# Filler matmuls on the tensor engine around the layer-norm, routing and slot-counting waits

A Trainium2 kernel in raw Bass, reviewed for correctness before it was run.

## The reference

~~~python
import math
import jax, jax.numpy as jnp
from jax import lax
import numpy as np
D_MODEL = 1024
BATCH = 1
SEQ = 256
DEPTH = 2
HEAD_DIM = 64
GLA_WIDTH = D_MODEL // 4
GLA_HEADS = GLA_WIDTH // HEAD_DIM
GLA_GATE_RANK = 16
GLA_GATE_TAU = 16.0
GLA_CHUNK = 16
SSD_WIDTH = D_MODEL // 2
SSD_HEADS = SSD_WIDTH // HEAD_DIM
SSD_GROUPS = 2
SSD_HEADS_PER_GROUP = SSD_HEADS // SSD_GROUPS
SSD_STATE = 64
SSD_CONV = 4
SSD_CHUNK = 64
SSD_XBC = SSD_WIDTH + 2 * SSD_GROUPS * SSD_STATE
RWKV_WIDTH = D_MODEL // 4
RWKV_HEADS = RWKV_WIDTH // HEAD_DIM
RWKV_DECAY_RANK = 64
RWKV_A_RANK = 64
RWKV_GATE_RANK = 128
RWKV_GN_EPS = 64e-5
MIX_WIDTH = GLA_WIDTH + SSD_WIDTH + RWKV_WIDTH
GLA_SPLITS = (GLA_WIDTH, GLA_WIDTH, GLA_WIDTH, GLA_WIDTH, GLA_GATE_RANK)
SSD_SPLITS = (SSD_WIDTH, SSD_XBC, SSD_HEADS)
RWKV_SPLITS = (RWKV_WIDTH, RWKV_WIDTH, RWKV_WIDTH, RWKV_DECAY_RANK, RWKV_A_RANK, RWKV_GATE_RANK)
GLA_COLS = sum(GLA_SPLITS)
SSD_COLS = sum(SSD_SPLITS)
RWKV_COLS = sum(RWKV_SPLITS)
N_IN = GLA_COLS + SSD_COLS + RWKV_COLS
N_EXPERTS = 16
N_EXPERT_GROUPS = 4
EXPERTS_PER_GROUP = N_EXPERTS // N_EXPERT_GROUPS
TOP_K = 2
EXPERT_FF = D_MODEL // 2
DEEPNORM_ALPHA = (2 * DEPTH) ** 0.25
DEEPNORM_BETA = (8 * DEPTH) ** -0.25
LN_EPS = 1e-5
kernel_name = "hymba_style_gla_ssd_rwkv7_grouped_moe_deepnorm"
def _offsets(sizes):
    out, acc = [], 0
    for s in sizes[:-1]:
        acc += s
        out.append(acc)
    return out
def layer_norm(x, g, b, eps=LN_EPS):
    xf = x.astype(jnp.float32)
    mu = jnp.mean(xf, axis=-1, keepdims=True)
    var = jnp.mean(jnp.square(xf - mu), axis=-1, keepdims=True)
    return ((xf - mu) * lax.rsqrt(var + eps) * g + b).astype(x.dtype)
def rms_norm(x, g, eps=LN_EPS):
    xf = x.astype(jnp.float32)
    return xf * lax.rsqrt(jnp.mean(jnp.square(xf), axis=-1, keepdims=True) + eps) * g
def token_shift(x):
    return jnp.pad(x, ((0, 0), (1, 0), (0, 0)))[:, :-1]
def causal_depthwise_conv(x, w, b):
    k_w, ch = w.shape
    y = lax.conv_general_dilated(x, w.astype(x.dtype)[:, None, :], window_strides=(1,),
                                 padding=[(k_w - 1, 0)], dimension_numbers=('NWC', 'WIO', 'NWC'),
                                 feature_group_count=ch)
    return y + b
def scan_chunk_states(d_state, decay):
    def step(s, inp):
        d, dec = inp
        return dec * s + d, s
    s0 = jnp.zeros_like(d_state[:, 0])
    _, s_in = lax.scan(step, s0, (jnp.moveaxis(d_state, 1, 0), jnp.moveaxis(decay, 1, 0)))
    return jnp.moveaxis(s_in, 0, 1)
def gla_mixer(q, k, v, g, a_lr, w_alpha, b_alpha, norm_g):
    f32 = jnp.float32
    bsz, seq, _ = q.shape
    n_chunks = seq // GLA_CHUNK
    shape = (bsz, n_chunks, GLA_CHUNK, GLA_HEADS, HEAD_DIM)
    log_a = jax.nn.log_sigmoid((a_lr @ w_alpha + b_alpha).astype(f32)) / GLA_GATE_TAU
    qc = q.astype(f32).reshape(shape) * HEAD_DIM ** -0.5
    kc = k.astype(f32).reshape(shape)
    vc = v.astype(f32).reshape(shape)
    cum = jnp.cumsum(log_a.reshape(shape), axis=2)
    causal = jnp.tril(jnp.ones((GLA_CHUNK, GLA_CHUNK), dtype=bool))[:, :, None, None]
    decay = jnp.exp(jnp.where(causal, cum[:, :, :, None] - cum[:, :, None, :], -jnp.inf))
    scores = jnp.einsum('bcthk,bcshk,bctshk->bchts', qc, kc, decay)
    o = jnp.einsum('bchts,bcshv->bcthv', scores, vc)
    cum_last = cum[:, :, -1]
    d_state = jnp.einsum('bcshk,bcshv->bchkv', kc * jnp.exp(cum_last[:, :, None] - cum), vc)
    s_in = scan_chunk_states(d_state, jnp.exp(cum_last)[..., None])
    o = o + jnp.einsum('bcthk,bchkv->bcthv', qc * jnp.exp(cum), s_in)
    o = rms_norm(o.reshape(bsz, seq, GLA_HEADS, HEAD_DIM), norm_g) * \
        jax.nn.silu(g.astype(f32).reshape(bsz, seq, GLA_HEADS, HEAD_DIM))
    return o.reshape(bsz, seq, GLA_WIDTH)
def ssd_mixer(z, xbc, dt_raw, conv_w, conv_b, dt_bias, a_log, d_skip, norm_g):
    f32 = jnp.float32
    bsz, seq, _ = z.shape
    n_chunks = seq // SSD_CHUNK
    G, E, P, M = SSD_GROUPS, SSD_HEADS_PER_GROUP, HEAD_DIM, SSD_STATE
    xbc = jax.nn.silu(causal_depthwise_conv(xbc, conv_w, conv_b).astype(f32))
    xs, bm, cm = jnp.split(xbc, [SSD_WIDTH, SSD_WIDTH + G * M], axis=-1)
    xs = xs.reshape(bsz, n_chunks, SSD_CHUNK, G, E, P)
    bm = bm.reshape(bsz, n_chunks, SSD_CHUNK, G, M)
    cm = cm.reshape(bsz, n_chunks, SSD_CHUNK, G, M)
    dt = jax.nn.softplus(dt_raw.astype(f32) + dt_bias).reshape(bsz, n_chunks, SSD_CHUNK, G, E)
    da = dt * (-jnp.exp(a_log.astype(f32))).reshape(G, E)
    cs = jnp.cumsum(da, axis=2)
    xdt = xs * dt[..., None]
    causal = jnp.tril(jnp.ones((SSD_CHUNK, SSD_CHUNK), dtype=bool))[:, :, None, None]
    seg = jnp.exp(jnp.where(causal, cs[:, :, :, None] - cs[:, :, None, :], -jnp.inf))
    cb = jnp.einsum('bctgm,bcsgm->bctsg', cm, bm)
    y = jnp.einsum('bctsg,bctsge,bcsgep->bctgep', cb, seg, xdt)
    cs_last = cs[:, :, -1]
    d_state = jnp.einsum('bcsgm,bcsge,bcsgep->bcgepm', bm, jnp.exp(cs_last[:, :, None] - cs), xdt)
    s_in = scan_chunk_states(d_state, jnp.exp(cs_last)[..., None, None])
    y = y + jnp.einsum('bctgm,bctge,bcgepm->bctgep', cm, jnp.exp(cs), s_in)
    y = y + d_skip.astype(f32).reshape(G, E, 1) * xs
    y = y.reshape(bsz, seq, SSD_WIDTH) * jax.nn.silu(z.astype(f32))
    y = rms_norm(y.reshape(bsz, seq, G, SSD_WIDTH // G), norm_g.reshape(G, SSD_WIDTH // G))
    return y.reshape(bsz, seq, SSD_WIDTH)
def rwkv7_mixer(cols, mu, w0, w2, a0, a2, g2, k_k, k_a, r_k, ln_g, ln_b):
    f32 = jnp.float32
    bsz, seq, _ = cols.shape
    H, N = RWKV_HEADS, HEAD_DIM
    cols = cols.astype(f32)
    cols = cols + (token_shift(cols) - cols) * mu
    r, k, v, w_lr, a_lr, g_lr = jnp.split(cols, _offsets(RWKV_SPLITS), axis=-1)
    w = -jax.nn.softplus(-(w0 + jnp.tanh(w_lr) @ w2)) - 0.5
    decay = jnp.exp(-jnp.exp(w.astype(f32)))
    a = jax.nn.sigmoid(a0 + a_lr @ a2)
    g = jax.nn.sigmoid(g_lr) @ g2
    heads = lambda t: t.astype(f32).reshape(bsz, seq, H, N)
    kk = heads(k * k_k)
    kk = kk / jnp.maximum(jnp.linalg.norm(kk, axis=-1, keepdims=True), 1e-12)
    k = heads(k * (1.0 + (a - 1.0) * k_a))
    r, v, decay, a = heads(r), heads(v), heads(decay), heads(a)
    def step(s, inp):
        r_t, w_t, k_t, v_t, kk_t, a_t = inp
        sa = jnp.einsum('bhvk,bhk->bhv', s, -kk_t)
        s = s * w_t[:, :, None, :] + sa[..., None] * (kk_t * a_t)[:, :, None, :] + v_t[..., None] * k_t[:, :, None, :]
        return s, jnp.einsum('bhvk,bhk->bhv', s, r_t)
    tm = lambda t: jnp.moveaxis(t, 1, 0)
    s0 = jnp.zeros((bsz, H, N, N), f32)
    _, y = lax.scan(step, s0, (tm(r), tm(decay), tm(k), tm(v), tm(kk), tm(a)))
    y = jnp.moveaxis(y, 0, 1)
    y = layer_norm(y, ln_g.reshape(H, N), ln_b.reshape(H, N), eps=RWKV_GN_EPS)
    y = y + jnp.sum(r * k * r_k, axis=-1, keepdims=True) * v
    return y.reshape(bsz, seq, RWKV_WIDTH) * g
def grouped_moe(x, router_w, router_b, w_gate, w_up, w_down):
    f32 = jnp.float32
    bsz, seq, dm = x.shape
    h = x.reshape(-1, dm)
    scores = jax.nn.sigmoid((h @ router_w).astype(f32))
    sel = (scores + router_b).reshape(-1, N_EXPERT_GROUPS, EXPERTS_PER_GROUP)
    group_score = jnp.sum(lax.top_k(sel, 2)[0], axis=-1)
    best_group = jnp.argmax(group_score, axis=-1)
    in_group = jax.nn.one_hot(best_group, N_EXPERT_GROUPS, dtype=f32)[..., None] > 0
    masked = jnp.where(in_group, sel, -jnp.inf).reshape(-1, N_EXPERTS)
    _, top_idx = lax.top_k(masked, TOP_K)
    top_w = jnp.take_along_axis(scores, top_idx, axis=-1)
    top_w = top_w / jnp.sum(top_w, axis=-1, keepdims=True)
    gate = jnp.sum(jax.nn.one_hot(top_idx, N_EXPERTS, dtype=f32) * top_w[..., None], axis=1)
    gate = gate.astype(h.dtype)
    out = jnp.zeros_like(h)
    for e in range(N_EXPERTS):
        he = jax.nn.silu(h @ w_gate[e]) * (h @ w_up[e])
        out = out + gate[:, e:e + 1] * (he @ w_down[e])
    return out.reshape(bsz, seq, dm)
def setup_inputs(seed: int = 0) -> dict:
    key = jax.random.key(seed)
    ks = iter(jax.random.split(key, 48))
    f32 = jnp.float32
    L = DEPTH
    nrm = lambda shape, scale: jax.random.normal(next(ks), shape, f32) * scale
    uni = lambda shape, lo, hi: jax.random.uniform(next(ks), shape, f32, lo, hi)
    ones_n = lambda shape: 1.0 + nrm(shape, 0.02)
    dt0 = jnp.exp(uni((L, SSD_HEADS), math.log(1e-3), math.log(1e-1)))
    ramp = (jnp.arange(RWKV_WIDTH, dtype=f32) / (RWKV_WIDTH - 1)) ** 0.85
    return {
        "x": nrm((BATCH, SEQ, D_MODEL), 1.0),
        "w_in": nrm((L, D_MODEL, N_IN), D_MODEL ** -0.5),
        "gla_w_alpha": nrm((L, GLA_GATE_RANK, GLA_WIDTH), GLA_GATE_RANK ** -0.5),
        "gla_b_alpha": nrm((L, GLA_WIDTH), 0.1),
        "gla_norm_g": ones_n((L, HEAD_DIM)),
        "ssd_conv_w": nrm((L, SSD_CONV, SSD_XBC), SSD_CONV ** -0.5),
        "ssd_conv_b": nrm((L, SSD_XBC), 0.02),
        "ssd_dt_bias": dt0 + jnp.log(-jnp.expm1(-dt0)),
        "ssd_A_log": jnp.log(uni((L, SSD_HEADS), 1.0, 16.0)),
        "ssd_D": ones_n((L, SSD_HEADS)),
        "ssd_norm_g": ones_n((L, SSD_WIDTH)),
        "rwkv_mu": uni((L, RWKV_COLS), 0.0, 1.0),
        "rwkv_w0": -6.0 + 5.0 * ramp + nrm((L, RWKV_WIDTH), 0.1),
        "rwkv_w2": nrm((L, RWKV_DECAY_RANK, RWKV_WIDTH), 0.1),
        "rwkv_a0": nrm((L, RWKV_WIDTH), 0.1),
        "rwkv_a2": nrm((L, RWKV_A_RANK, RWKV_WIDTH), 0.1),
        "rwkv_g2": nrm((L, RWKV_GATE_RANK, RWKV_WIDTH), RWKV_GATE_RANK ** -0.5),
        "rwkv_k_k": 0.85 + nrm((L, RWKV_WIDTH), 0.02),
        "rwkv_k_a": ones_n((L, RWKV_WIDTH)),
        "rwkv_r_k": nrm((L, RWKV_HEADS, HEAD_DIM), 0.1),
        "rwkv_ln_g": ones_n((L, RWKV_WIDTH)),
        "rwkv_ln_b": nrm((L, RWKV_WIDTH), 0.02),
        "w_out": nrm((L, MIX_WIDTH, D_MODEL), MIX_WIDTH ** -0.5 * DEEPNORM_BETA),
        "ln1_g": ones_n((L, D_MODEL)),
        "ln1_b": nrm((L, D_MODEL), 0.02),
        "router_w": nrm((D_MODEL, N_EXPERTS), D_MODEL ** -0.5),
        "router_b": nrm((N_EXPERTS,), 0.01),
        "exp_w_gate": nrm((L, N_EXPERTS, D_MODEL, EXPERT_FF), D_MODEL ** -0.5),
        "exp_w_up": nrm((L, N_EXPERTS, D_MODEL, EXPERT_FF), D_MODEL ** -0.5),
        "exp_w_down": nrm((L, N_EXPERTS, EXPERT_FF, D_MODEL), EXPERT_FF ** -0.5 * DEEPNORM_BETA),
        "ln2_g": ones_n((L, D_MODEL)),
        "ln2_b": nrm((L, D_MODEL), 0.02),
    }
def reference(x, w_in, gla_w_alpha, gla_b_alpha, gla_norm_g, ssd_conv_w, ssd_conv_b, ssd_dt_bias,
              ssd_A_log, ssd_D, ssd_norm_g, rwkv_mu, rwkv_w0, rwkv_w2, rwkv_a0, rwkv_a2, rwkv_g2,
              rwkv_k_k, rwkv_k_a, rwkv_r_k, rwkv_ln_g, rwkv_ln_b, w_out, ln1_g, ln1_b, router_w,
              router_b, exp_w_gate, exp_w_up, exp_w_down, ln2_g, ln2_b):
    for l in range(DEPTH):
        proj = x @ w_in[l]
        gla_cols, ssd_cols, rwkv_cols = jnp.split(proj, [GLA_COLS, GLA_COLS + SSD_COLS], axis=-1)
        gq, gk, gv, gg, ga = jnp.split(gla_cols, _offsets(GLA_SPLITS), axis=-1)
        sz, sxbc, sdt = jnp.split(ssd_cols, _offsets(SSD_SPLITS), axis=-1)
        o_gla = gla_mixer(gq, gk, gv, gg, ga, gla_w_alpha[l], gla_b_alpha[l], gla_norm_g[l])
        o_ssd = ssd_mixer(sz, sxbc, sdt, ssd_conv_w[l], ssd_conv_b[l], ssd_dt_bias[l], ssd_A_log[l],
                          ssd_D[l], ssd_norm_g[l])
        o_rwkv = rwkv7_mixer(rwkv_cols, rwkv_mu[l], rwkv_w0[l], rwkv_w2[l], rwkv_a0[l], rwkv_a2[l],
                             rwkv_g2[l], rwkv_k_k[l], rwkv_k_a[l], rwkv_r_k[l], rwkv_ln_g[l], rwkv_ln_b[l])
        heads_out = jnp.concatenate([o_gla.astype(x.dtype), o_ssd.astype(x.dtype), o_rwkv.astype(x.dtype)], axis=-1)
        x = layer_norm(DEEPNORM_ALPHA * x + heads_out @ w_out[l], ln1_g[l], ln1_b[l])
        ffn = grouped_moe(x, router_w, router_b, exp_w_gate[l], exp_w_up[l], exp_w_down[l])
        x = layer_norm(DEEPNORM_ALPHA * x + ffn, ln2_g[l], ln2_b[l])
    return x
_drawn_inputs = setup_inputs
def setup_inputs(seed=0):
    import zlib
    import numpy as np
    out = dict(_drawn_inputs(seed))
    spreads = {}
    factors = {'ssd_norm_g': 2.948,
     'rwkv_a0': 8.0,
     'rwkv_k_k': 2.935,
     'rwkv_ln_g': 3.982,
     'rwkv_ln_b': 2.967}
    for name, (base, spread) in spreads.items():
        noise = np.random.default_rng([zlib.crc32(name.encode()), seed]).standard_normal(out[name].shape)
        drawn = base * np.exp(spread * noise) if base else spread * noise
        out[name] = __import__('jax').numpy.asarray(drawn.astype(out[name].dtype))
    for name, factor in factors.items():
        out[name] = (out[name] * factor).astype(out[name].dtype)
    return out
~~~

## The kernel before

This version passed the check below.

Parts that the change does not touch are left out, as marked.

~~~python
from contextlib import ExitStack
import concourse.bass as bass
import numpy as np
from concourse import mybir
ALU = mybir.AluOpType
ACT = mybir.ActivationFunctionType
AX = mybir.AxisListType
F32 = mybir.dt.float32
P = 128
HALF = 64
def hybrid_trunk(nc: bass.Bass, t: dict, out: bass.AP):
    L, D, N_IN = t["w_in"].shape
    S = t["x"].shape[1]
    TT = S // P
    KD = D // P
    NE = t["exp_w_gate"].shape[1]
    FF = t["exp_w_gate"].shape[3]
    FB = FF // P
    GW = t["gla_w_alpha"].shape[2]
    RANK = t["gla_w_alpha"].shape[1]
    SW = t["ssd_norm_g"].shape[1]
    SH = t["ssd_D"].shape[1]
    RW = t["rwkv_w0"].shape[1]
    HD = t["gla_norm_g"].shape[1]
    NH = GW // HD
    XBC = t["ssd_conv_w"].shape[2]
    TAPS = t["ssd_conv_w"].shape[1]
    XB = XBC // P
    NG = 4
    EPG = NE // NG
    CH = 64
    NC = S // CH
    ALPHA = float((2 * L) ** 0.25)
    EPS = 1e-5
    GN_EPS = 64e-5
    BCOL = 512
# ... lines 37 to 41 left out
    NSLOT = 8
    MORE = 4
    SL = 64
    ROUNDS = S // SL
    GU = 8
    def w_in_cols(l, c, n):
        return t["w_in"][l, :, c:c + n].rearrange("(p k) n -> p k n", k=KD)
    def blocks(l):
        b = [("rw0", [(w_in_cols(l, o_rw, BCOL), 0)]),
# ... lines 51 to 62 left out
    def expert_loads(l):
        def gate_up(e):
            for h in range(2):
                for kind in ("gate", "up"):
                    src = t[f"exp_w_{kind}"][l, e].rearrange("(p k) f -> p k f", k=KD)
                    yield f"{kind}{e}", h, [(halved(src, h), 0)]
        def down(e):
# ... lines 70 to 105 left out
    with ExitStack() as ctx:
        def sb(name, shape, dt=F32):
            return ctx.enter_context(nc.sbuf_tensor(name, shape, dt))
        class Signal:
            def __init__(self, name, per=1):
                self.sem, self.per, self.given = ctx.enter_context(nc.semaphore(name)), per, 0
            def __call__(self, l, n=None):
                return self.sem, l * self.per + (self.per if n is None else n)
        class Chain:
            def __init__(self, name):
                self.sem, self.n = ctx.enter_context(nc.semaphore(name)), 0
# ... lines 117 to 121 left out
        bank = [ctx.enter_context(nc.psum_tensor(f"bank{i}", [P, 512], F32)) for i in range(8)]
        ring = sb("ring", [P, NSLOT, 4, BCOL])
        x_tm = sb("x_rows", [P, TT, D])
        x_cm = sb("x_cm", [P, KD, S])
        ident = sb("ident", [P, P])
        ident2 = sb("ident2", [P, HD])
        head_ones = sb("head_ones", [P, P])
# ... lines 129 to 142 left out
        alpha_w = sb("alpha_w", [RANK, L, GW])
        rout_w = sb("rout_w", [P, KD, NE])
        rout_b = sb("rout_b", [P, NE])
        ln_vec = sb("ln_vec", [P, 2, D])
# ... lines 147 to 167 left out
        def mx(name, shape):
            return mixers.enter_context(nc.sbuf_tensor(name, shape, F32))
# ... lines 170 to 209 left out
        x_lo = sb("x_lo", [P, TT, D], F32R)
        xg = [sb(f"xg{i}", [P, KD, GU * SL]) for i in range(2)]
        pick = sb("pick", [P, TT, GU * SL], F32R)
        pos_t = sb("pos_t", [NE, S], F32R)
        pos_rows = sb("pos_rows", [P, NE, S], mybir.dt.bfloat16)
        pick_t = sb("pick_t", [P, S], F32R)
        gu = x_cm[:, 0:2].rearrange("p k s -> p (k s)")
        act_g = x_cm[:, 2].rearrange("p (b s) -> p b s", b=FB)
        he = x_cm[:, 3].rearrange("p (b s) -> p b s", b=FB)
        y_hi = sb("y_hi", [P, BCOL], F32R)
        y_lo = sb("y_lo", [P, BCOL], F32R)
        slot_full = [ctx.enter_context(nc.semaphore(f"slot_full{i}")) for i in range(NSLOT + MORE)]
        x_loaded = ctx.enter_context(nc.semaphore("x_loaded"))
        rows_loaded = ctx.enter_context(nc.semaphore("rows_loaded"))
        small_loaded = ctx.enter_context(nc.semaphore("small_loaded"))
        ln_loaded = Signal("ln_loaded", 2 * 32)
        gn_loaded = Signal("gn_loaded", 32)
        stored = ctx.enter_context(nc.semaphore("stored"))
        masks_done = ctx.enter_context(nc.semaphore("masks_done"))
        s_small = ctx.enter_context(nc.semaphore("s_small"))
        rows_zero = ctx.enter_context(nc.semaphore("rows_zero"))
        pool_step = ctx.enter_context(nc.semaphore("pool_step"))
        vec_turned = ctx.enter_context(nc.semaphore("vec_turned"))
        vec_ready = ctx.enter_context(nc.semaphore("vec_ready"))
        SIG = {}
        STEPS = dict(t_gather=1, t_gcol=1 / GU, t_turn=1, t_scat=1,
                     v_pick=1 / GU, v_gcol=1 / GU, v_gu=1, v_he=1, v_pick_t=1, v_ylo=1,
                     s_xg=1, s_silu=1, s_yhi=1)
        BOTH = ("t_wgu", "t_wd", "t_pos", "t_prow", "s_pos", "s_prow", "v_prow")
# ... lines 239 to 280 left out
        V, A, T, G = nc.vector, nc.scalar, nc.tensor, nc.gpsimd
        block = ctx.enter_context(nc.Block())
        CROWD = SL + 0.5
# ... lines 284 to 310 left out
        def experts_t(pe, l, rounds):
            N, st = NE * rounds, Steps(l, rounds)
            at, mark = st.at, st.mark
            def gather(k, g, out_):
                for j in range(TT):
                    for x in (x_hi, x_lo):
                        m = T.matmul(out_[:], x[:, j, k::KD], pick[:, j, :],
                                     start=(j == 0 and x is x_hi), stop=(j == TT - 1 and x is x_lo))
                mark(m, "t_gather")
# ... lines 320 to 347 left out
            def turn(n):
# ... lines 349 to 351 left out
                for fb in range(FB):
                    m = T.transpose(b_turn[:, tile_(fb)], gu[:, fb::FB], ident[:])
                mark(m, "t_turn")
            def down(n):
# ... lines 356 to 395 left out
            pe.wait_ge(*at("v_pick", 1))
            for k in range(KD):
                if k >= 4:
                    pe.wait_ge(*at("s_xg", k - 3))
                gather(k, 0, bank[k % 4])
            slot_gates(0)
            for j in range(TT):
                m = T.transpose(b_turn[0:NE, tile_(j)], pos[:, j, :], ident[:])
            inc(m, "t_pos")
            for n in range(N):
# ... lines 406 to 435 left out
        def experts_s(act, l, rounds):
# ... lines 437 to 451 left out
            def row_copies(part):
# ... lines 453 to 456 left out
                inc(ins, "s_prow")
            for k in range(KD):
                x_take(k, bank[k % 4])
            act.wait_ge(*done("t_pos", l))
# ... lines 461 to 575 left out
                        flat = src.rearrange("l (b p) -> (l b) p", p=P)
                    sp.dma_start(vec_rows[at:at + L * per, :], flat).then_inc(rows_loaded, 16)
            for n, (l, name, h, parts) in enumerate(loads):
                if n == 2:
                    load_rows()
                slot = slot_of[n]
                if before[n] is not None:
                    sp.wait_ge(*done(*last_use(*loads[before[n]][:3])))
                if slot >= NSLOT and (before[n] is None or loads[before[n]][0] < l):
                    sp.wait_ge(*done("s_xhi", l))
                for src, c in parts:
                    dst = slot_ap(slot)
                    if c is None:
                        dst = dst.rearrange("p (b x) n -> p b (x n)", b=2)
                    else:
                        dst = dst[:, :, c:c + src.shape[2]]
                    sp.dma_start(dst, src).then_inc(slot_full[slot], 16)
            sp.wait_ge(*done("v_x2", L - 1))
            for j in range(TT):
                sp.dma_start(out[0, tile_(j), :], x_tm[:, j, :]).then_inc(stored, 16)
            sp.wait_ge(stored, 16 * TT)
        @block.gpsimd
        def _(pool):
            n = 0
            def step(ins):
                nonlocal n
                ins.then_inc(pool_step, 1)
                n += 1
                pool.wait_ge(pool_step, n)
            def keep(ap, base, pattern, mult, op=ALU.is_ge):
                step(G.affine_select(out=ap, in_=ap, compare_op=op, fill=0.0, base=base, pattern=pattern,
                                     channel_multiplier=mult))
            G.memset(vec_rows[:], 0.0).then_inc(rows_zero, 1)
            step(G.memset(ident[:], 1.0))
            keep(ident[:], 0, [[-1, P]], 1)
            keep(ident[:], 0, [[1, P]], -1)
            step(G.memset(place[:], 1.0))
            for i, sign in enumerate((1, -1)):
                keep(place[:, i].rearrange("p (a b) -> p a b", a=EPG), -1, [[sign, EPG], [-sign, EPG]], 0)
            for m in (ident2, head_ones, tri_incl, tri_after, tri_before, all_ones, chunk_mask, level_mask, level0_tm,
                      scan_reset):
                one = 0.0 if m is level_mask else 1.0
                step(G.memset(m[:], one))
            for h in range(2):
                keep(ident2[HALF * h:HALF * h + HALF, :], 0, [[-1, HD]], 1)
                keep(ident2[HALF * h:HALF * h + HALF, :], 0, [[1, HD]], -1)
            halves2 = head_ones[:].rearrange("p (b c) -> p b c", b=2)
            keep(halves2, 0, [[-HALF, 2], [0, HALF]], 1)
            keep(halves2, HALF - 1, [[HALF, 2], [0, HALF]], -1)
            step(G.tensor_copy(ident_r[:], ident[:]))
            keep(tri_incl[:], 0, [[1, P]], -1)
            keep(tri_after[:], -1, [[-1, P]], 1)
            keep(tri_before[:], -1, [[1, P]], -1)
            step(G.iota(slot_row[:], [[1, S]], base=0, channel_multiplier=0, allow_small_or_imprecise_dtypes=True))
            for h in range(2):
                step(G.iota(slot_col[SL * h:SL * h + SL, :], [[SL, ROUNDS]], base=0, channel_multiplier=1,
                            allow_small_or_imprecise_dtypes=True))
            step(G.memset(g_col[0:SL], 1.0))
            for i in range(2):
                m = chunk_mask[:, i, :].rearrange("p (b c) -> p b c", b=2)
                keep(m, 0, [[-CH, 2], [0, CH]], 1)
                keep(m, i - 1, [[CH, 2], [1, CH]], -1)
            for j in range(6):
                m, nb = 2 ** j, P // 2 ** (j + 1)
                v = level_mask[:, j, :].rearrange("p (b h i) -> p b h i", h=2, i=m)[:, :, 1, :]
                step(G.memset(v, 1.0))
                keep(v, 0, [[-2 * m, nb], [0, m]], 1)
                keep(v, m - 1, [[2 * m, nb], [0, m]], -1)
            v = level0_tm[:].rearrange("p (b h) -> p b h", h=2)
            step(G.memset(v[:, :, 1], 0.0))
            keep(v[:, :, 0], -1, [[-2, P // 2]], 1)
            keep(v[:, :, 0], 1, [[2, P // 2]], -1)
            step(G.memset(scan_reset[:].rearrange("p (c i) -> p c i", i=CH)[:, :, 0], 0.0))
            for ap, value in ((ln_shift, 15 * float(np.log(2.0))), (eps_ln, EPS), (eps_gn, GN_EPS)):
                step(G.memset(ap[:], value))
            G.memset(unit_gain[:], 1.0).then_inc(masks_done, 1)
            for l in range(L):
                if l:
                    pool.wait_ge(*done("v_x2", l - 1))
                for which in range(2):
                    if which:
                        pool.wait_ge(*done("v_x1", l))
                    for i, name in enumerate(("ln1_g", "ln1_b") if which == 0 else ("ln2_g", "ln2_b")):
                        pool.dma_start(ln_vec[:, i, :], t[name][l].partition_broadcast(P)).then_inc(ln_loaded.sem, 16)
                    if which == 0:
                        for i, name in enumerate(("rwkv_ln_g", "rwkv_ln_b")):
                            pool.dma_start(gn_vec[:, i, :], t[name][l].partition_broadcast(P)) \
                                .then_inc(gn_loaded.sem, 16)
        @block.tensor
        def _(pe):
            def weights(l, name):
                a = index[l, name, 0]
                for q in (a, a + 1):
                    pe.wait_ge(slot_full[slot_of[q]], landed[q])
                return ring[:, slot_of[a]:slot_of[a] + 2].rearrange("p h k n -> p (h k) n")
            rows_chain = Chain("t_rows")
            def rows_done(m):
                rows_chain.add(m)
                rows_chain.join(pe)
            def turn_tile(j, name):
                for i in range(4):
                    for k in (2 * i, 2 * i + 1):
                        m = T.transpose(bank[i][:, (k % 2) * S + P * j:(k % 2) * S + P * j + P], x_tm[:, j, k::KD], ident[:])
                    if name == "t_x1" or j == TT - 1:
                        inc(m, name)
            def turn_x(l):
                for j in range(TT):
                    if l:
                        pe.wait_ge(*done("v_x2", l - 1, j + 1))
                    turn_tile(j, "t_x")
            def project(l, i):
                if i < 2:
                    pass
                elif i - 2 < 8:
                    pe.wait_ge(*done("v_proj", l, i - 1))
                else:
                    pe.wait_ge(*done(("s_qk", "s_qk", "s_vg", "v_gnvar")[i - 10], l, (1, 2, 1, 1)[i - 10]))
                dst = bank[i % 2 if i < 13 else 5]
                name = ("rw0", "rw0", "rw1", "rw1", "xbc0", "xbc0", "xbc1", "xbc1", "qk", "qk", "vg", "vg", "z", "z")[i]
                w = weights(l, name)
                def cm(out_, c, n):
                    for k in range(KD):
                        m = T.matmul(out_, w[:, k, c:c + n], x_cm[:, k, :], start=(k == 0), stop=(k == KD - 1))
                    return m
                def tm(out_, j, c, n):
                    for k in range(KD):
                        m = T.matmul(out_, x_cm[:, k, tile_(j)], w[:, k, c:c + n], start=(k == 0), stop=(k == KD - 1))
                    return m
                if i == 7:
                    c = XBC - BCOL
                    cm(dst[0:RANK, 0:S], c + SH, RANK)
                    for j in range(TT):
                        m = tm(dst[:, S + SH * j:S + SH * j + SH], j, c, SH)
                elif i < 10:
                    for b in range(2):
                        m = cm(dst[:, b * S:b * S + S], (2 * (i % 2) + b) * P if i != 6 else b * P, P)
                else:
                    m = tm(dst[:], i % 2, 0, BCOL)
                inc(m, "t_proj")
            for l in range(L):
                def proj(i):
                    project(l, i)
                if l == 0:
                    pe.wait_ge(x_loaded, 16 * TT)
                    pe.wait_ge(pool_step, 3)
                    turn_x(0)
                pe.wait_ge(*done("s_x", l))
                for i in range(4):
                    proj(i)
                    if l == 0 and i == 0:
                        pe.wait_ge(rows_loaded, 16 * (len(rows) + 1))
                        T.transpose(bank[4][:, 0:P], vec_rows[:], ident[:]).then_inc(vec_turned, 1)
                if l == 0:
                    pe.wait_ge(masks_done, 1)
                    pe.wait_ge(small_loaded, 16 * (6 + 3 * L))
                proj(4)
                pe.wait_ge(*done("v_gates", l, 1))
                for b in range(2):
                    m = T.matmul(bank[2][:, b * S:b * S + S], lr_w[0:HALF, l, b * P:b * P + P],
                                 fac[3][0:HALF, 0, :], start=True, stop=True)
                inc(m, "t_lowrank")
                for b in range(2):
                    m = T.matmul(bank[3][:, b * S:b * S + S], lr_w[HALF:P, l, b * P:b * P + P],
                                 rwc[HALF:P, 6, :], start=True, stop=True)
                inc(m, "t_lowrank")
                pe.wait_ge(*done("v_gates", l, 2))
                for j in range(TT):
                    m = T.matmul(bank[4][:, j * RW:j * RW + RW], fac[3][:, 1, tile_(j)], g2_w[:, l, :],
                                 start=True, stop=True)
                inc(m, "t_lowrank")
                pe.wait_ge(*done("s_sq", l))
                inc(T.matmul(bank[5][:], head_ones[:], fac[2], start=True, stop=True), "t_lowrank")
                for i in (5, 6, 7):
                    proj(i)
                proj(8)
                pe.wait_ge(*done("v_ssmax", l))
                pe.wait_ge(*done("v_proj", l, 8))
                for b in range(2):
                    m = T.matmul(bank[5][:, b * S:b * S + S], alpha_w[:, l, b * P:b * P + P], alr[:],
                                 start=True, stop=True)
                inc(m, "t_glaz")
                for j in range(TT):
                    for b in range(2):
                        m = T.transpose(bank[6][:, j * RW + b * P:j * RW + b * P + P], rwc[:, 4 + b, tile_(j)], ident[:])
                inc(m, "t_turned")
                pe.wait_ge(*done("v_bonus", l))
                pe.wait_ge(*done("s_g", l))
                for j in range(TT):
                    for b in range(2):
                        m = T.matmul(bank[4][:, j * NH + 2 * b:j * NH + 2 * b + 2], fac[0][:, b, tile_(j)],
                                     head_ones[:, 0:P:HALF], start=True, stop=True)
                inc(m, "t_turned")
                for src, dst, ready in ((ar_cm[:, :, 0, :], bank[7], "v_ratio"), (k_cm, bank[3], "v_kcm"),
                                        (b_cm, bank[2], "v_bcm")):
                    pe.wait_ge(*done(ready, l))
                    for j in range(TT):
                        for b in range(2):
                            m = T.transpose(dst[:, j * RW + b * P:j * RW + b * P + P], src[:, b, tile_(j)], ident[:])
                    inc(m, "t_turned")
                proj(9)
# ... lines 776 to 904 left out
                for j in range(TT):
                    for b in range(4):
                        m = T.transpose(bank[j][:, tile_(b)], xbc[:, b, tile_(j)], ident[:])
                    inc(m, "t_ssd_tm")
                inc(T.transpose(bank[2][:, 0:P], xbc[:, 4, tile_(0)], ident[:]), "t_ssd_tm")
                pe.wait_ge(*done("v_da", l))
                T.matmul(bank[2][:, 2 * P:2 * P + SH], tri_after[:], da[:, 0, :], start=True, stop=True)
# ... lines 912 to 925 left out
                    for i in range(4):
                        m = T.matmul(dst[:, tile_(i)], seg_in(q, i), tri_incl[:], start=True, stop=True)
                    inc(m, "t_seg")
                proj(13)
                for j in range(TT):
                    pe.wait_ge(*done("v_w", l, 2 * j + 2))
                    pe.wait_ge(*done("s_xs", l, j + 1))
                    pe.wait_ge(*done("v_xdt", l, j + 1))
                    for h in range(SH):
                        m = T.matmul(bank[j][:, h * HD:h * HD + HD], seg_w(2 * j + h // 4, h % 4),
                                     xdt(j)[:, h * HD:h * HD + HD], start=True, stop=True)
                    inc(m, "t_yssd")
                pe.wait_ge(*done("v_xw", l))
                pe.wait_ge(*done("s_xs", l, 3))
                pe.wait_ge(*done("s_edge", l))
                for g in range(2):
                    ps = slice(HALF * g, HALF * g + HALF)
                    m = T.matmul(bank[2][ps, 0:4 * HD], b_tm[:, ps], xw[:, 4 * HD * g:4 * HD * g + 4 * HD],
                                 start=True, stop=True)
                inc(m, "t_sssd")
                pe.wait_ge(*done("v_sssd", l))
                pe.wait_ge(*done("s_seg", l, 2))
                for g in range(2):
                    ps = slice(HALF * g, HALF * g + HALF)
                    m = T.matmul(bank[6][:, 4 * HD * g:4 * HD * g + 4 * HD], xbc[ps, 5, tile_(1)], st_ssd[ps, :],
                                 start=True, stop=True)
                    if g == 0:
                        rows_done(m)
                inc(m, "t_yssd")
                pe.wait_ge(*done("v_gqk", l))
                pe.wait_ge(*done("v_w", l))
                for j in range(TT):
                    for b in range(2):
                        m = T.transpose(bank[3][:, j * GW + b * P:j * GW + b * P + P], gla_k[:, b, tile_(j)], ident[:])
                inc(m, "t_gkt")
                pe.wait_ge(*done("s_seg", l))
                for par in range(2):
                    for j in range(TT):
                        for h in (par, par + 2):
                            ps, b = halves(h)
                            m = T.matmul(bank[(4, 7)[j]][:, tile_(h)], gla_k[ps, b, tile_(j)], gla_q[ps, b, tile_(j)],
                                         start=True, stop=True)
                        if par:
                            inc(m, "t_gsc")
                    if not par:
                        rows_done(m)
                pe.wait_ge(*done("s_gln", l))
                for c in range(NC - 1):
                    pc, j = halves(c)
                    for h in range(NH):
                        ps, b = halves(h)
                        hs = slice(h * HD, h * HD + HD)
                        m = T.matmul(bank[2][ps, (c * 2 + b) * HD:(c * 2 + b) * HD + HD], gla_kt[pc, j, hs],
                                     gla_vg[pc, j, hs], start=True, stop=True)
                    if c < NC - 2:
                        rows_done(m)
                inc(m, "t_sgla")
                pe.wait_ge(*done("s_z", l))
                for j in range(TT):
                    pe.wait_ge(*done("v_gsc", l, j + 1))
                    for h in range(NH):
                        hs = slice(h * HD, h * HD + HD)
                        T.matmul(bank[5][:, j * GW + h * HD:j * GW + h * HD + HD], gsc(j, h), gla_vg[:, j, hs],
                                 start=(j == 0 and h == 0), stop=False, skip_group_check=True)
                pe.wait_ge(*done("v_sgla", l))
                from_state(gla_q, st_gla, "t_ygla")
                def heads_cm(i):
                    for b in (2 * i, 2 * i + 1):
                        for j in range(TT):
                            m = T.transpose(bank[i][:, (b % 2) * S + P * j:(b % 2) * S + P * j + P],
                                            heads[:, j, b * P:b * P + P], ident[:])
                    inc(m, "t_cat")
                def mix(j, hf, part):
                    w = weights(l, f"out{hf}")
                    for b in part:
                        m = T.matmul(bank[4 + 2 * hf + j][:], x_cm[:, b, tile_(j)], w[:, b, :], start=(b == 2),
                                     stop=(b == 1))
                    if b == 1:
                        inc(m, "t_mix")
                pe.wait_ge(*done("v_heads", l, 1))
                heads_cm(3)
                pe.wait_ge(*done("v_heads", l, 2))
                heads_cm(1)
                heads_cm(2)
                pe.wait_ge(*done("s_cat", l, 6))
                mix(0, 0, range(2, KD))
                pe.wait_ge(*done("v_heads", l, 3))
                heads_cm(0)
                mix(0, 1, range(2, KD))
                pe.wait_ge(*done("s_cat", l, 8))
                mix(0, 0, range(2))
                mix(0, 1, range(2))
                for hf in range(2):
                    mix(1, hf, [*range(2, KD), 0, 1])
                for j in range(TT):
                    pe.wait_ge(*done("v_x1", l, j + 1))
                    turn_tile(j, "t_x1")
                    pe.wait_ge(*done("s_x1", l, 4 * j + 4))
                    for k in range(KD):
                        m = T.matmul(bank[4][:, j * NE:j * NE + NE], x_cm[:, k, tile_(j)], rout_w[:, k, :],
                                     start=(k == 0), stop=(k == KD - 1))
                inc(m, "t_route")
                pe.wait_ge(*done("v_sel", l))
                sel = rt[:, 3]
                T.matmul(bank[5][:, 0:NE], tri_before[:], sel[:, 0], start=True, stop=True)
                T.matmul(bank[5][:, NE:2 * NE], tri_before[:], sel[:, 1], start=True, stop=False)
                T.matmul(bank[5][:, NE:2 * NE], all_ones[:], sel[:, 0], start=False, stop=True)
                T.matmul(bank[5][:, 2 * NE:3 * NE], all_ones[:], sel[:, 0], start=True, stop=False)
                inc(T.matmul(bank[5][:, 2 * NE:3 * NE], all_ones[:], sel[:, 1], start=False, stop=True), "t_slots")
                two_ways(pe, l, lambda rounds: experts_t(pe, l, rounds))
                if l < L - 1:
                    turn_x(l + 1)
        E_HALF = float(np.exp(-0.5))
        def conv_taps(l, i):
            for b in range(2):
                blk = 2 * (i - 4) + b
                for tap in range(TAPS - 1):
                    s = TAPS - 1 - tap
                    yield (xbc[:, blk, s:], bank[i % 2][:, b * S:b * S + S - s], vcol("ssd_conv_w", l, tap * XB + blk))
        @block.vector
        def _(dve):
            c = Chain("v_chain")
            def do(ins):
                c.add(ins)
                c.join(dve)
            def recip1(ap, plus=True):
                do(V.tensor_scalar(ap, ap, 1.0, None, ALU.add))
                return V.reciprocal(ap, ap)
            dve.wait_ge(vec_turned, 1)
            c.add(V.tensor_copy(vec[:], bank[4][:, 0:n_rows]))
            dve.wait_ge(small_loaded, 16 * (6 + 3 * L))
            c.join(dve)
            for dst, name, sc_, off in ((om_mu, "rwkv_mu", -1.0, 1.0), (om_ka, "rwkv_k_a", -1.0, 1.0),
                                        (neg_w0, "rwkv_w0", -1.0, 0.0), (neg_a0, "rwkv_a0", -1.0, 0.0)):
                at, per = rows[name]
                c.add(V.tensor_scalar(dst[:], vec[:, at:at + L * per], sc_, off, ALU.mult, ALU.add))
            c.join(dve)
            dve.wait_ge(s_small, 1)
            V.tensor_scalar(ssd_small[:, 1], ssd_small[:, 1], -1.0, None, ALU.mult).then_inc(vec_ready, 1)
            dve.wait_ge(vec_ready, 1)
            def cat(p):
                return p.rearrange("p b s -> p (b s)")
            def anchors(cum, an):
                v = cum.rearrange("p b (c i) -> p b c i", i=CH)
                do(V.tensor_copy(an[:, :, 0, :], v[:, :, :, CH // 2 - 1]))
                do(V.tensor_tensor(an[:, :, 1, :], v[:, :, :, CH - 1], an[:, :, 0, :], ALU.subtract))
                c.add(V.tensor_tensor(an[:, :, 2, 0:NC - 1], an[:, :, 1, 0:NC - 1], an[:, :, 0, 1:NC], ALU.add))
                do(V.tensor_copy(an[:, :, 2, NC - 1:NC], an[:, :, 1, NC - 1:NC]))
            def minus_anchor(out_, cum, an):
                for b in range(2):
                    i = V.tensor_tensor(out_[:, b].rearrange("p (c i) -> p c i", i=CH),
                                        cum[:, b].rearrange("p (c i) -> p c i", i=CH),
                                        wide(an[:, b, 0, :], CH), ALU.subtract)
                    if b == 0:
                        c.add(i)
                return i
            def low_part_of(l, j):
                dve.wait_ge(*done("s_xhi", l, j + 1))
                inc(V.tensor_tensor(x_lo[:, j], x_tm[:, j], x_hi[:, j].bitcast(F32), ALU.subtract), "v_xlo")
            def layer_norm(l, which):
                def moments(j):
                    for hf in range(2):
                        if which == 0:
                            dve.wait_ge(*done("t_mix", l, 2 * j + hf + 1))
                        else:
                            dve.wait_ge(*done("t_scat", l))
                        cs = slice(hf * 512, hf * 512 + 512)
                        do(V.scalar_tensor_tensor(out=x_tm[:, j, cs], in0=x_tm[:, j, cs], scalar=ALPHA,
                                                  in1=bank[4 + 2 * hf + j if which == 0 else 2 * j + hf][:],
                                                  op0=ALU.mult, op1=ALU.add))
                        c.add(V.bn_stats(bn6[:, j, hf, :], x_tm[:, j, cs]))
                    c.join(dve)
                    inc(V.bn_aggr(bn2[:, j, :], bn6[:, j].rearrange("p a b -> p (a b)")), "v_var")
                def normalize(j):
                    dve.wait_ge(ln_loaded.sem, 64 * l + 32 * (which + 1))
                    dve.wait_ge(*done("v_var", l, 2 * which + j + 1))
                    do(V.scalar_tensor_tensor(out=x_tm[:, j], in0=x_tm[:, j], scalar=bn2[:, j, 0:1], in1=ln_vec[:, 0],
                                              op0=ALU.subtract, op1=ALU.mult))
                    dve.wait_ge(*done("s_rstd", l, 2 * which + j + 1))
                    inc(V.scalar_tensor_tensor(out=x_tm[:, j], in0=x_tm[:, j], scalar=bn2[:, j, 1:2], in1=ln_vec[:, 1],
                                               op0=ALU.mult, op1=ALU.add), "v_x1" if which == 0 else "v_x2")
                if which == 0:
                    for j in range(TT):
                        moments(j)
                        normalize(j)
                        low_part_of(l, j)
                else:
                    for part in (moments, normalize):
                        for j in range(TT):
                            part(j)
            for l in range(L):
                for i in range(4):
                    dve.wait_ge(*done("s_mu", l, i + 1))
                    for b in range(2):
                        k = 2 * i + b
                        ins = V.scalar_tensor_tensor(out=rwc[:, k, 1:], in0=bank[i % 2][:, b * S:b * S + S - 1],
                                                     scalar=vcol("rwkv_mu", l, k), in1=rwc[:, k, 1:],
                                                     op0=ALU.mult, op1=ALU.add)
                        if b == 0:
                            c.add(ins)
                    c.join(dve)
                    inc(ins, "v_proj")
                dve.wait_ge(*done("v_proj", l, 4))
                if l == 0:
                    dve.wait_ge(masks_done, 1)
# ... lines 1131 to 1207 left out
                for j in range(TT):
# ... lines 1209 to 1212 left out
                    do(V.tensor_tensor(inv[:, j], bank[2 + j][:].rearrange("p (h s) -> p h s", h=NH),
                                       each(level0_tm[:], NH), ALU.mult))
                    do(V.tensor_tensor(inv_t[:, j], inv_t[:, j], each(ident[:], NH), ALU.add))
                    inc(V.tensor_tensor(inv[:, j], inv[:, j], each(ident[:], NH), ALU.add), "v_inv0")
                def gla_cum():
                    dve.wait_ge(*done("s_ge", l))
# ... lines 1219 to 1405 left out
                do(V.tensor_reduce(gs, pr.rearrange("p k m -> p m k"), AX.X, ALU.max))
                pairs = x_cm[:, 0:2]
                def ranks(out_, v, n, K):
                    shape = [P, n, K, K]
# ... lines 1410 to 1442 left out
        def _(act):
# ... lines 1444 to 1449 left out
            small = [(lr_w[0:HALF], t["rwkv_w2"].rearrange("l r c -> r l c")),
                     (lr_w[HALF:P], t["rwkv_a2"].rearrange("l r c -> r l c")),
                     (g2_w[:], t["rwkv_g2"].rearrange("l r c -> r l c")),
                     (alpha_w[:], t["gla_w_alpha"].rearrange("l r c -> r l c")),
                     (rout_w[:], t["router_w"].rearrange("(p k) e -> p k e", k=KD)),
                     (rout_b[:], t["router_b"].partition_broadcast(P))]
            for i, name in enumerate(("ssd_dt_bias", "ssd_A_log", "ssd_D")):
# ... lines 1457 to 1463 left out
            for l in range(L):
                for i in range(4):
                    act.wait_ge(*done("t_x", l, i + 1))
                    inc(A.activation(x_cm[:, 2 * i:2 * i + 2, :], bank[i][:].rearrange("p (k s) -> p k s", k=2),
                                     ACT.Copy), "s_x")
                if l == 0:
# ... lines 1470 to 1591 left out
                def cat_cm(n, i):
                    act.wait_ge(*done("t_cat", l, n))
                    for b in range(2):
                        inc(A.activation(x_cm[:, 2 * i + b, :], bank[i][:, b * S:b * S + S], ACT.Copy,
                                         scale=cat_gain(l, 2 * i + b)), "s_cat")
                for j in range(TT):
# ... lines 1598 to 1615 left out
                def x1_cm(j, i):
                    act.wait_ge(*done("t_x1", l, 4 * j + i + 1))
                    inc(A.activation(x_cm[:, 2 * i:2 * i + 2, tile_(j)], bank[i][:].rearrange("p (k s) -> p k s", k=2)
                                     [:, :, tile_(j)], ACT.Copy), "s_x1")
                ln_rstd(0, 0)
# ... lines 1621 to 1635 left out
_INS = ["x", "w_in", "gla_w_alpha", "gla_b_alpha", "gla_norm_g", "ssd_conv_w", "ssd_conv_b", "ssd_dt_bias", "ssd_A_log",
# ... lines 1637 to 1639 left out
def kernel(**inputs):
# ... lines 1641 to 1646 left out
    for name in _INS:
        a = _np.ascontiguousarray(inputs[name])
        arrays[f"in_{name}"] = a
        aps[name] = nc.dram_tensor(f"in_{name}", a.shape, _mybir.dt.from_np(a.dtype), kind="ExternalInput").ap()
    shape = inputs["x"].shape
    out = nc.dram_tensor("out_x", shape, _mybir.dt.float32, kind="ExternalOutput").ap()
# ... lines 1653 to 1656 left out
~~~

## The change

The tensor engine sits idle while the vector and scalar engines finish the first layer norm, the router's selection and the slot positions, and its clock gate may fall back to half rate. A helper `keep_busy(b, n)` issues matmuls of the identity against `x_cm` into a bank whose contents are no longer needed. It is called before the second tile's transposes, after the router logits, and after the slot counts, so that the expert matmuls start on a warm array. The results are never read.

~~~diff
--- before.py
+++ after.py
@@ -667,8 +667,11 @@
                 a = index[l, name, 0]
                 for q in (a, a + 1):
                     pe.wait_ge(slot_full[slot_of[q]], landed[q])
                 return ring[:, slot_of[a]:slot_of[a] + 2].rearrange("p h k n -> p (h k) n")
+            def keep_busy(b, n):
+                for i in range(n):
+                    T.matmul(bank[b][:, 0:S], ident[:], x_cm[:, i % KD, :], start=True, stop=True)
             rows_chain = Chain("t_rows")
             def rows_done(m):
                 rows_chain.add(m)
                 rows_chain.join(pe)
@@ -1017,22 +1020,26 @@
                 mix(0, 1, range(2))
                 for hf in range(2):
                     mix(1, hf, [*range(2, KD), 0, 1])
                 for j in range(TT):
+                    if j:
+                        keep_busy(6, 2)
                     pe.wait_ge(*done("v_x1", l, j + 1))
                     turn_tile(j, "t_x1")
                     pe.wait_ge(*done("s_x1", l, 4 * j + 4))
                     for k in range(KD):
                         m = T.matmul(bank[4][:, j * NE:j * NE + NE], x_cm[:, k, tile_(j)], rout_w[:, k, :],
                                      start=(k == 0), stop=(k == KD - 1))
                 inc(m, "t_route")
+                keep_busy(6, 12)
                 pe.wait_ge(*done("v_sel", l))
                 sel = rt[:, 3]
                 T.matmul(bank[5][:, 0:NE], tri_before[:], sel[:, 0], start=True, stop=True)
                 T.matmul(bank[5][:, NE:2 * NE], tri_before[:], sel[:, 1], start=True, stop=False)
                 T.matmul(bank[5][:, NE:2 * NE], all_ones[:], sel[:, 0], start=False, stop=True)
                 T.matmul(bank[5][:, 2 * NE:3 * NE], all_ones[:], sel[:, 0], start=True, stop=False)
                 inc(T.matmul(bank[5][:, 2 * NE:3 * NE], all_ones[:], sel[:, 1], start=False, stop=True), "t_slots")
+                keep_busy(6, 6)
                 two_ways(pe, l, lambda rounds: experts_t(pe, l, rounds))
                 if l < L - 1:
                     turn_x(l + 1)
         E_HALF = float(np.exp(-0.5))
~~~

## The check

The check is the build for the chip, then a run in the instruction-level simulator with its race detector on. The run must end, and the outputs must be finite and agree with the reference within bounds. The ways it can end:

A. it passes
B. a data race: two accesses to the same memory (SBUF, PSUM or DRAM) that nothing orders, a PSUM bank conflict among them
C. a semaphore race: a wait that different increments can meet, or an increment or clear that is not ordered with a wait and can change what the wait sees
D. deadlock or hang: instructions wait on each other for ever, whether the build finds the cycle, the simulator stops, or the run times out
E. NaN or inf turns up in an output or on the way
F. wrong values: finite, but they differ from the reference by more than the check allows
G. a read of memory that was never written or still holds another tile's data, or an access out of bounds
H. the build refuses the kernel: no space, an operand or instruction that the hardware rules do not allow, or a check of the builder such as low-precision accumulation
I. the chip stops the program with an error

## The review, before the run

**What the helper touches.** Each call reads `ident` and `x_cm[:, i % KD, :]`, all 256 columns, and writes `bank[6][:, 0:S]` with `start=True, stop=True`. It increments nothing and waits for nothing. So semaphore counts cannot change, and no new wait can hang. The open questions are who else uses bank 6 and who else writes `x_cm`.

**Bank 6.** `mix(0, 1, …)` writes `bank[4 + 2*1 + 0]`, which is bank 6. Its reader is `moments(0)`, whose `do(...)` joins before `normalize(0)` gives the first `v_x1`. The first filler runs only for `j == 1`, after the `j == 0` trip has waited on `done("v_x1", l, 1)`. That read is over, so this is safe. `moments(1)` reads banks 5 and 7, `x1_cm` reads banks 0 to 3, and the router and slot results sit in banks 4 and 5. Any later use of bank 6 by the experts starts with PE writes behind the fillers in program order. Safe.

**First call, `keep_busy(6, 2)`.** It reads `x_cm[:, 0]` and `x_cm[:, 1]`.
- Columns of tile 0 were written by `x1_cm(0, i)`, and PE has waited on `done("s_x1", l, 4)`.
- Columns of tile 1 still hold the concatenated heads, covered by the wait on `done("s_cat", l, 8)`.
- The scalar engine overwrites tile 1 only after `done("t_x1", l, 4 * j + i + 1)` with `j = 1`. PE gives those counts after the fillers.

Initialised and ordered.

**Second call, `keep_busy(6, 12)`.** This is the place that deserves the least trust. It stands after `inc(m, "t_route")` and before `pe.wait_ge(*done("v_sel", l))`. For i = 0 to 11 the index `i % KD` gives 0…7, 0, 1, 2, 3, so blocks 0 and 1 of `x_cm` are each read twice, at i = 0, 8 and i = 1, 9.

In the same interval the vector engine computes the selection. Its routing code says `pairs = x_cm[:, 0:2]`, just ahead of `def ranks(out_, v, n, K)`, whose `shape = [P, n, K, K]` is the pairwise comparison table. So blocks 0 and 1 become vector scratch, written to produce the ranks behind `v_sel`.

Before the change this reuse was legal, because the last PE read of `x_cm` was the router matmul carrying `t_route`. The routing chain starts from that count. Now PE reads the same bytes after the increment:
- The vector's write is ordered after the router matmul, not after the fillers.
- `v_sel` orders the vector's writes before PE's next real matmul, but the fillers precede that wait.
- PE gives no count between `t_route` and `t_slots`, so the vector cannot be waiting on the fillers by another route.

Read and write of `x_cm[:, 0:2]` are therefore unordered. They are also close in time. Twelve fp32 products of 256 columns take microseconds, and the selection's short vector ops fall in that window. The product is discarded, so outputs would stay right, but a race detector judges the accesses, not the use of the result.

**Third call, `keep_busy(6, 6)`.** It reads blocks 0 to 5 after `v_sel`, so the ranking is past. `gu`, `act_g` and `he` alias blocks 0 to 3. Their writes depend on expert matmuls that PE issues later, so they are ordered. Any use of `pairs` after `t_slots` would repeat the fault, but the shown lines do not indicate one.

**Build rules.** Both operands are fp32 with 128 partitions, and the output is 256 fp32 columns in one bank. The stationary operand spans all rows, so no row-tile conflict arises that would need `rows_done`. Accepted.

**Numerics.** Bank 6 is rewritten by real work with a fresh `start` before anyone reads it. No output changes, and no NaN source appears.

Chances: A 8%, B 86%, C 1%, D 1%, E 0.5%, F 1.5%, G 1%, H 0.5%, I 0.5%.

Forecast: B

## The result

The version failed with a data race.

~~~text
RaceCondition: Single-core race (core 0)
WRITE(x_cm) without proper synchronization with prior op READ(x_cm) which is PE instruction #660, but this WRITE is only synchronized with PE instructions through #651.
Prior Instruction I-1496 :  PE Matmult out=[dt.float32@bank6_set:[[512, 128], [1, 256]]] in=[dt.float32@x_cm_set:[[2048, 128], [1, 256]], dt.float32@ident_set:[[128, 128], [1, 128]]] start_tensor_calc=True stop_tensor_calc=True tile_size=(128, 128) tile_position=(0, 0) 
Current Instruction I-12536 : DVE TensorTensor wait:S[v_chain]>=134 out=[dt.float32@x_cm_set:[[2048, 128], [1, 32]]] in=[dt.float32@rg_set:[[32, 128], [4, 2], [0, 4], [1, 4]], dt.float32@rg_set:[[32, 128], [1, 8], [0, 4]]] op=AluOpType.is_ge  update:S[v_chain]++1
~~~

## The repair

A later version passed the same check. Against the failing version:

~~~diff
--- before.py
+++ after.py
@@ -664,19 +664,19 @@
         @block.tensor
         def _(pe):
             def weights(l, name):
                 a = index[l, name, 0]
                 for q in (a, a + 1):
                     pe.wait_ge(slot_full[slot_of[q]], landed[q])
                 return ring[:, slot_of[a]:slot_of[a] + 2].rearrange("p h k n -> p (h k) n")
             def keep_busy(b, n):
                 for i in range(n):
-                    T.matmul(bank[b][:, 0:S], ident[:], x_cm[:, i % KD, :], start=True, stop=True)
+                    T.matmul(bank[b][:, 0:S], ident[:], level_mask[:, 0:2], start=True, stop=True)
             rows_chain = Chain("t_rows")
             def rows_done(m):
                 rows_chain.add(m)
                 rows_chain.join(pe)
             def turn_tile(j, name):
                 for i in range(4):
                     for k in (2 * i, 2 * i + 1):
                         m = T.transpose(bank[i][:, (k % 2) * S + P * j:(k % 2) * S + P * j + P], x_tm[:, j, k::KD], ident[:])
                     if name == "t_x1" or j == TT - 1:
~~~

## Why

**The lines.** The change adds `keep_busy(6, 12)` directly after `inc(m, "t_route")`, and each filler reads `x_cm[:, i % KD, :]`. The vector engine's routing code names the same memory as scratch with `pairs = x_cm[:, 0:2]`, next to `def ranks(out_, v, n, K)` and its `shape = [P, n, K, K]`.

**Order of events.** On the tensor engine, the last matmul that uses `rout_w` carries `t_route`. The twelve fillers follow it, and then comes `pe.wait_ge(*done("v_sel", l))`. The fillers increment nothing. Before the change, the router matmul was the last tensor-engine read of `x_cm` ahead of the selection, so a vector engine that had seen `t_route` could safely overwrite blocks 0 and 1. After the change, reads of those blocks lie behind the count. The `v_sel` wait also stands behind the fillers, so it orders only later tensor-engine work.

**Reading the message.**
- The write is a vector `is_ge` into `x_cm` with 32 elements per partition. That fits a `[P, n, K, K]` table of 2 × 4 × 4, as the first input pattern `[4, 2], [0, 4], [1, 4]` shows.
- The earlier read is a matmul of `ident` with 256 columns of `x_cm` into `bank6`, which is the shape of a filler. The row step 2048 is KD × S = 8 × 256.
- The write is ordered after tensor-engine instructions through #651, and the read is #660. If #651 is the matmul with `t_route`, i = 0 is #652 and i = 8 is #660. Since 8 % 8 = 0, that filler reads block 0, which is half of `pairs`. The message prints no start offset, so which 32 columns the vector engine writes is not shown.

Taking #651 for the router matmul is an inference. The vector engine's own wait on `t_route` is not among the lines shown, and the printed instruction shows only its `v_chain` wait. That #660 then falls on a filler that reads part of `pairs` supports the inference.

**The repair.** The only line changed replaces `x_cm[:, i % KD, :]` by `level_mask[:, 0:2]`. The Pool engine fills that mask during setup, before `masks_done`, and the tensor engine waits for `masks_done` in the first layer, ahead of every filler. No shown line writes it afterwards. Each block of the mask has 128 columns, so `0:2` gives 256 columns and the output `bank[b][:, 0:S]` still fits.

The repair removes the conflicting access, so it is a cure and not a silenced check: no filler reads `pairs` bytes any more, and the tensor engine reads no part of `x_cm` between `t_route` and its wait for `v_sel`. Later reads, such as the transposes of `gu`, come after that wait. The three calls, their places, their counts and bank 6 are unchanged, and the repaired version passed. That clears bank 6, and the positions of the calls taken by themselves; the position behind `t_route` mattered together with the operand `x_cm`.

**Not settled.** The message names one pair of accesses. The fillers i = 0, 1 and 9 also read blocks 0 and 1 in the same interval, and whether the checker would have reported them is not shown. Whether the third call, `keep_busy(6, 6)`, would have raced with `x_cm` as its operand is not shown either. The layer in which the race was reported is not printed. Another order, with `t_route` put on the last filler, would also cover the read but would delay the selection (not run).

## On a chip

By the code shown, the outputs would probably stay right: a filler might read half-written scratch, but its product goes to bank 6, no shown line reads that product, and reading does not disturb the vector engine's write. The overview page of the Trainium skill says that engines run independently and that unsynchronised access to the same memory is a real hazard, so the overlap itself can occur on a chip. No chip run is shown, and later users of bank 6 lie partly in lines left out.

## The review in hindsight

The forecast and the cause were right. The deciding step was to list the blocks that `i % KD` selects and set them against `pairs = x_cm[:, 0:2]`, then to note that "The vector's write is ordered after the router matmul, not after the fillers." The message confirms it: a filler's read of `x_cm`, a vector write into the same buffer, and ordering that stops nine tensor-engine instructions short of the read.

The review also separated the three calls by their position relative to `t_route` and `v_sel`. The passing repair keeps all three in place and changes only the operand, which agrees with its view that bank 6 was safe.

Among the steps that went beyond the lines shown are these two: that the routing chain starts from `t_route`, and that bank 6 is rewritten with a fresh start before it is read. The result fits the first, and the passing repair is consistent with the second. Neither weakened the conclusion.

## What to carry to other kernels

When an instruction is added whose result nobody uses, check its operands as strictly as its output, because its reads still have to be ordered against later writers. Look for the last semaphore increment that tells other engines a buffer is free; a read placed behind that increment is not covered by it. Search for every alias of the operand, such as a slice reused as scratch. A constant that nothing rewrites after setup is a good candidate for the operand, as in the passing repair; check also that the engine has waited for the setup to finish and that nobody else is using the output bank.
